# A change to a kernel

A Trainium2 kernel in raw Bass. Each change is traced through the code before it is run; then its result is given, and at the end why.

## The inputs

From the reference program:

~~~python
D_MODEL = 1024
BATCH = 1
SEQ = 512
DEPTH = 2
N_MIXERS = 2
N_LAYERS_A = (DEPTH + 1) // 2
N_LAYERS_B = DEPTH // 2
MLA_HEADS = 8
QK_NOPE = 128
QK_ROPE = 64
V_DIM = 128
Q_LORA = 384
KV_LORA = 256
ROPE_THETA = 10000.0
SWA_HEADS = 16
SWA_KV_HEADS = 4
SWA_HEAD_DIM = 64
WINDOW = 128
D_FF = 4 * D_MODEL
BLOCK_Q = 128
EPS = 1e-6
DEPTH_2 = 1
HEAD_DIM = 64
HEADS_PER_GROUP = 4
DILATED_GROUPS = ((128, 1), (512, 4), (2048, 16))
N_GROUPS = len(DILATED_GROUPS)
N_ATTN_HEADS = N_GROUPS * HEADS_PER_GROUP
ATTN_WIDTH = N_ATTN_HEADS * HEAD_DIM
ATTN_OUT_WIDTH = HEADS_PER_GROUP * HEAD_DIM
ROT_DIM = HEAD_DIM // 4
ROPE_THETA_2 = 500000.0
BLOCK = 128
POOL_WINDOWS = (2, 4, 8, 16)
POOL_GROUP_WIDTH = 128
POOL_WIDTH = len(POOL_WINDOWS) * POOL_GROUP_WIDTH
N_BRANCHES = 2
IN_WIDTH = 3 * ATTN_WIDTH + POOL_WIDTH + N_BRANCHES * D_MODEL
D_FF_2 = 2816
RMS_EPS = 1e-6
_drawn_inputs = setup_inputs
def setup_inputs(seed=0):
    out = dict(first_inputs(seed))
    for name, value in second_inputs(seed + 1).items():
        if name != "x":
            out[name + "_2"] = value
    return out
def setup_inputs(seed=0):
    import zlib
    import numpy as np
    out = dict(_drawn_inputs(seed))
    spreads = {}
    factors = {'g_mix': 5.706,
     'mla_g_q': 8.0,
     'mla_g_kv': 8.0,
     'swa_b_qkv': 8.0,
     'swa_sinks': 15.22,
     'swa_b_o': 8.0,
     'ffn1_norm_2': 6.457,
     'mix_norm_2': 6.213,
     'pool_scale_2': 18.306,
     'ffn2_norm_2': 25.495,
     'final_norm_2': 7.423}
    for name, (base, spread) in spreads.items():
        noise = np.random.default_rng([zlib.crc32(name.encode()), seed]).standard_normal(out[name].shape)
        drawn = base * np.exp(spread * noise) if base else spread * noise
        out[name] = __import__('jax').numpy.asarray(drawn.astype(out[name].dtype))
    for name, factor in factors.items():
        out[name] = (out[name] * factor).astype(out[name].dtype)
    return out
~~~

## The kernel

This version passes the check below. Parts that the changes do not touch are left out, as marked.

~~~python
import concourse.bass as bass
from concourse import mybir
from contextlib import ExitStack
S = 512
D = 1024
F32 = mybir.dt.float32
F32R = mybir.dt.float32r
I32 = mybir.dt.int32
ALU = mybir.AluOpType
ACT = mybir.ActivationFunctionType
AX = mybir.AxisListType
EPS = 1e-6
KB = 1024
# ... lines 14 to 17 left out
HALF = (slice(0, 256), slice(256, 512))
# ... lines 19 to 24 left out
class Queues:
# ... lines 26 to 28 left out
    def _add(self, eng, sem, by, fn, waits):
# ... lines 30 to 33 left out
        self.q[eng].append((flat(waits), fn, sem, by))
        return tok
    def act(self, fn, *waits):
        return self._add("act", "act", 1, fn, waits)
    def dve(self, fn, *waits):
        return self._add("dve", "dve", 1, fn, waits)
    def pe(self, fn, *waits, sig=False):
        return self._add("pe", "pe" if sig else None, 1, fn, waits)
    def pool(self, fn, *waits):
        return self._add("pool", "pool", 1, fn, waits)
    def dma(self, sem, out, in_, *waits, eng="sp"):
        return self._add(eng, sem, 16, lambda e: e.dma_start(out, in_), waits)
    def now(self, *engs):
        return [(e, self.n[e]) for e in engs]
# ... lines 48 to 59 left out
        self.ids, self.at, self.rel, self.busy = list(range(n)), 0, [None] * n, set()
    def only(self, *ids):
        self.ids, self.at = list(ids), 0
    def next(self):
        return self.ids[self.at % len(self.ids)]
    def take(self):
        for _ in self.ids:
            i = self.next()
            self.at += 1
            if i not in self.busy:
                return i
        assert False, "no slot is free"
def bass_two_blocks(nc, A, out):
    Q = Queues()
    act, dve, pe, pool, dma, now = Q.act, Q.dve, Q.pe, Q.pool, Q.dma, Q.now
    ctx = ExitStack()
    with ctx:
# ... lines 77 to 83 left out
        def sb(shape, dt, offset):
            names[0] += 1
            return nc.alloc_sbuf_tensor_at(f"t{names[0]}", shape, dt, offset=offset)
# ... lines 87 to 91 left out
        AR = place(66 * KB + 512)
# ... lines 93 to 100 left out
        o_st = place(80 * 4)
# ... lines 102 to 105 left out
        X = sb([128, 8, S], F32, o_x)
# ... lines 107 to 110 left out
        RT = sb([128, S], F32, o_r)
# ... lines 112 to 115 left out
        ident, causal, rot = CONST[:, 0, :], CONST[:, 1, :], CONST[:, 2, :]
# ... lines 117 to 119 left out
        MOD = sb([128, 2, 48], F32, o_mod)
        GS = sb([128, 4, 8], F32, o_gs)
        ST = sb([128, 64], F32, o_st)
        PS = ctx.enter_context(nc.psum_tensor("PS", [128, 8, 512], F32))
        tmps = Ring(NTMP)
        banks = Ring(8)
# ... lines 126 to 131 left out
        POS = sb([128, S], I32, AR + 20 * KB)
        PA = sb([128, S], F32, AR + 22 * KB)
        PB = sb([128, S], F32, AR + 24 * KB)
        PC = sb([128, S], F32, AR + 26 * KB)
        PD = sb([128, S], F32, AR + 28 * KB)
        COS = sb([128, S], F32, AR + 62 * KB)
        SIN = sb([128, S], F32, AR + 64 * KB)
# ... lines 139 to 171 left out
        t_vec = dma("vec", POS[:, :], A["positions"].to_broadcast([128, S]), eng="act")
        def col(name, j=0, k=1):
            return VEC[:, rows[name] + j:rows[name] + j + k]
        invf = VEC[:, 115:116]
# ... lines 176 to 183 left out
        banks.rel[b] = [t_e, t_silu]
        t = dve(lambda e: e.memset(TMP[0][:, 0:128], 1.0))
        t_ones = dve(lambda e: e.tensor_copy(ONESR[:, :], TMP[0][:, 0:128]), t)
        tmps.rel[0] = t_ones
# ... lines 188 to 192 left out
        t_cols = []
        mod_tok = {}
# ... lines 195 to 216 left out
        def take_tmp():
            for _ in range(NTMP):
                i = tmps.take()
                if tmps.rel[i] != "held":
                    break
            rel, tmps.rel[i] = tmps.rel[i], "held"
            assert rel != "held"
            return i, TMP[i], rel
# ... lines 225 to 350 left out
        def ahead():
            if state["split"] < len(plan):
                if plan[state["split"]]["kind"] == "a" or w_ring.rel[w_ring.next()] != "held":
                    split()
# ... lines 355 to 361 left out
        w_in, w_out = wt(A["w_in_2"][0]), wt(A["w_out_2"][0])
# ... lines 363 to 380 left out
        def square(name, w, cols=2, per=512, ks=(4, 4), k0=0):
            for n in range(cols):
                k = k0
                for kt in ks:
                    weight(name, w[:, k:k + kt, n * per:(n + 1) * per], kt, per)
                    k += kt
# ... lines 387 to 436 left out
        def qk_plan(a):
            for c in (768, 0):
                w = w_in[:, :, c:c + 768].rearrange("p k (g a c) -> p k g a c", a=2, c=128)
# ... lines 440 to 447 stand in the diff
        for n in range(2):
            square("ga", w_in[:, :, 2816 + 512 * n:3328 + 512 * n], cols=1)
            if n == 0:
                weight("pw", w_pool, 4, 128)
            weight("ba", w_ba[:, :, 512 * n:512 * n + 512], 2, 512)
            square("gp", w_in[:, :, 3840 + 512 * n:4352 + 512 * n], cols=1)
            weight("bp", w_bp[:, :, 512 * n:512 * n + 512], 4, 512)
        square("out", w_out)
        glu_plan(A["ffn2_w1_2"][0], A["ffn2_w3_2"][0], A["ffn2_w2_2"][0])
        for _ in range(NRAW):
# ... lines 458 to 465 stand in the diff
            pe(lambda e: e.matmul(o, wh, xh, start=first, stop=False), waits)
            pe(lambda e: e.matmul(o, wh, xl, start=False, stop=False))
            return pe(lambda e: e.matmul(o, wl, xh, start=False, stop=last), sig=sig)
        def linear(name, nunits, outs, xs, evac, swap=False, halves=False, mid=None, frees_h=False):
# ... lines 470 to 491 stand in the diff
                            else:
                                t = mm3(o, wh, wl, xh, xl, first, last, waits, sig)
# ... lines 494 to 505 stand in the diff
                    if hf == len(parts) - 1:
                        done(it, t)
        x_tok = [[None, None] for _ in range(8)]
        h_tok = [[None, None] for _ in range(8)]
        h_rel = [None, None]
        ssq_rel, ssq_t = [None, None], [None, None]
        ssq2_rel, ssq2_t = [None, None], [None, None]
        r_rel = [None, None]
        SSQ2 = sb([128, S], F32, AR + 64 * KB)
        def x_at(j, cs):
            return [x_tok[j][i] for i in hs(cs)]
        adds = []
        def add_up():
            while adds:
                adds.pop(0)()
        def sumsq(j, src, t, cs=FULL, acc=SSQ, acc_t=ssq_t, rel_t=ssq_rel, scale=1.0, on=dve):
            if j == 0:
                new = act(lambda e: e.activation(acc[:, cs], src, ACT.Square, scale=scale), t,
                          [rel_t[i] for i in hs(cs)])
                for i in hs(cs):
                    acc_t[i] = new
                return
            i, tm, rel = take_tmp()
            ts = act(lambda e: e.activation(tm[:, cs], src, ACT.Square, scale=scale), t, rel)
            def add():
                new = on(lambda e: e.tensor_tensor(acc[:, cs], acc[:, cs], tm[:, cs], ALU.add), ts,
                          [acc_t[f] for f in hs(cs)])
                tmps.rel[i] = new
                for f in hs(cs):
                    acc_t[f] = new
            adds.append(add)
        def rsqrt(src, t, n, dst, cs, after):
            i, tm, rel = take_tmp()
            t = dve(lambda e: e.tensor_scalar(tm[:, cs], src, 1.0 / n, EPS, ALU.mult, ALU.add), t, rel)
            t_read = t
            t = act(lambda e: e.activation(tm[:, cs], tm[:, cs], ACT.Sqrt), t)
            t = dve(lambda e: e.reciprocal(dst[:, cs], tm[:, cs]), t, after)
            tmps.rel[i] = t
            return t_read, t
        def rstd(n, cs=FULL):
            add_up()
            b = banks.take()
            t = pe(lambda e: e.matmul(PS[:, b, cs], ones, SSQ[:, cs], start=True, stop=True),
                   [ssq_t[i] for i in hs(cs)], t_ones, banks.rel[b], sig=True)
            for i in hs(cs):
                ssq_rel[i] = t
            banks.rel[b], t = rsqrt(PS[:, b, cs], t, n, RT, cs, [r_rel[i] for i in hs(cs)])
            return t
        def normed(cs, gain, shift, t_r, t_mod, R=RT, rel=r_rel):
            held = {}
            after = [h_rel[i] for i in hs(cs)]
            for j in range(9):
# ... lines 558 to 570 left out
                if j >= 1:
# ... lines 572 to 577 left out
                    else:
                        tl = dve(lambda e, p=p, tm=tm: e.scalar_tensor_tensor(HLO[:, p, cs], tm[:, cs], shift(p),
# ... lines 580 to 584 left out
        def modulation(l, v):
            while not ((l, v) in mod_tok and (l, v + 1) in mod_tok):
                if late:
                    late.pop(0)[1]()
                else:
                    split()
            return [mod_tok[(l, v)], mod_tok[(l, v + 1)]]
        def plain_norm(name):
            return lambda hf: normed(HALF[hf], lambda j: col(name, j), None, rstd(D, HALF[hf]), None)
        def mod_norm(l, part):
            v = 3 * part
            t_mod = modulation(l, v)
            return lambda hf: normed(HALF[hf], lambda j: GS[:, 2 * l + part, j:j + 1],
                                     lambda j: MOD[:, l, 8 * v + j:8 * v + j + 1], rstd(D, HALF[hf]), t_mod)
        def hx(k, n, cs):
            return HHI[:, k, cs], HLO[:, k, cs], [h_tok[k][i] for i in hs(cs)]
        def hx_tok(k, n, cs):
            ts = slice(n * 128, n * 128 + 128)
            return HHI[:, k, ts], HLO[:, k, ts], h_tok[k][n // 2]
        def two_parts(hi, lo, src, t, *after):
            th = act(lambda e: e.activation(hi, src, ACT.Copy), t, after)
            tl = dve(lambda e: e.tensor_tensor(lo, src, hi.bitcast(F32), ALU.subtract), t, th, after)
            return [th, tl]
        def add_x(j, o, scale, t, t_scale, cs, stats=True):
            t = dve(lambda e: e.scalar_tensor_tensor(X[:, j, cs], o, scale, X[:, j, cs], ALU.mult, ALU.add),
                    t, x_at(j, cs), t_scale)
            for i in hs(cs):
                x_tok[j][i] = t
            add_up()
            if stats:
                sumsq(j, X[:, j, cs], t, cs)
            return t
        four = [(0, 128), (128, 128), (256, 128), (384, 128)]
        three = four[:3]
        def closing(norm):
            return dict(halves=True, mid={(1, 0, 1): lambda: norm(0)})
        def opening(norm):
            return dict(halves=True, mid={(0, 0, 1): lambda: norm(1)})
# ... lines 623 to 640 stand in the diff
            th = act(lambda e: e.activation(dst[a, :], src[a, :], ACT.Copy), t, after)
            tl = dve(lambda e: e.tensor_tensor(dst[b, :], src[a, :], dst[a, :].bitcast(F32), ALU.subtract), t, th,
                     after)
            return [th, tl]
        def doubled(hi, lo, src, e_half, t, *after):
# ... lines 646 to 650 left out
            tl = dve(lambda e: e.tensor_tensor(lo[a, :], src[a, :], hi[a, :].bitcast(F32), ALU.subtract), t, out, after)
            out += [tl, act(lambda e: e.activation(lo[b, :], lo[a, :].bitcast(F32), ACT.Copy), tl, after)]
            return out
        def masked_max(P, src, mask, st, t, *waits, first=-3.0e38):
# ... lines 655 to 672 left out
        t_cols.append(dve(lambda e, b=b: e.tensor_copy(VEC[:, 0:115], PS[:, b, 0:115]), t))
        t_cols.append(dve(lambda e, b=b: e.tensor_copy(MOD[:, :, :].rearrange("p l v -> p (l v)"), PS[:, b, 128:224]), t))
        banks.rel[b] = t_cols[1]
        late.pop(0)[1]()
        split()
        split()
        t_r = rstd(D)
        settle(True)
        TWO_PI = 6.283185307179586
        C1, C2 = 6.28125, 0.0019350051879882812
# ... lines 683 to 714 stand in the diff
        QRS = sb([128, 4, S], F32R, AR + 32 * KB)
        CQH = sb([128, 3, S], F32R, AR + 40 * KB)
        CQL = sb([128, 3, S], F32R, AR + 46 * KB)
# ... lines 718 to 721 left out
        KRH = sb([128, S], F32R, o_ssq)
        KRL = sb([128, S], F32R, o_r)
        def low_rank(n, gain, hi, lo, width, toks):
            held = []
            def evac(m, o, t, cs):
                if cs != HALF[1]:
                    held.append([*take_tmp(), []])
                i, tm, rel, ts = held[m]
                t = act(lambda e: e.activation(tm[:, cs], o, ACT.Copy), t, rel)
                ts.append(t)
# ... lines 732 to 741 stand in the diff
                    r_rel[0] = r_rel[1] = t1
                    tt = two_parts(hi[:, j, :], lo[:, j, :], tm[:, :], t1, t_arena)
                    tmps.rel[i] = tt
                    toks.append(tt)
            return evac, scale_of, norm
# ... lines 747 to 765 stand in the diff
                out = []
                for e_half in range(2):
                    h = 2 * p + e_half
                    qr_tok[h] = stacked(QRS[:, h % 4, :], tm, e_half, t, t_arena)
                    out += qr_tok[h]
                return out
            def evac(n, o, t, cs):
                if n == 0:
                    return rotated(o, t, COS[:, :], SIN[:, :], rot, t_tab, then)
                h = 2 * p + n - 1
                qn_tok[h] = two_parts(QNH[:, h % 4, :], QNL[:, h % 4, :], o, t, t_arena)
# ... lines 777 to 786 stand in the diff
            it = use("ukv")
            for hh in range(4):
                h = 4 * hb + hh
                b = banks.take()
# ... lines 791 to 811 left out
        SPOS = {3: (0, 0, 512), 2: (1, 0, 384), 0: (2, 0, 256), 1: (2, 256, 256)}
        POFF = [0, 128, 384, 768]
# ... lines 814 to 818 left out
        def m_scores(h):
            st = ST[:, 16 * (h % 4):16 * (h % 4) + 16]
            P = PBUF[PSLOT[h]]
# ... lines 822 to 853 left out
        def m_soft(h):
            st = ST[:, 16 * (h % 4):16 * (h % 4) + 16]
            P = PBUF[PSLOT[h]]
# ... lines 857 to 862 left out
        def m_turn(h):
            P = PBUF[PSLOT[h]]
            tl = {}
            for j in (0, 1, 3, 2):
                bk, c = TPOS[j]
                for i in range(j, 4):
                    t = pe(lambda e, bk=bk, c=c, i=i, j=j: e.transpose(
                        PS[:, bk, c + (i - j) * 128:c + (i - j) * 128 + 128],
                        P[:, POFF[i] + j * 128:POFF[i] + j * 128 + 128], ident), banks.rel[bk], soft[h][i],
                        sig=(i == 3))
# ... lines 873 to 880 left out
        def m_values(h):
# ... lines 882 to 890 left out
            for i, tm, t in pt_of[h].values():
                tmps.rel[i] = tpv
            banks.rel[ob] = tpv
        def m_out(h):
            ob = 6 + h % 2
            o_tok[h] = banks.rel[ob] = two_parts(HHI[:, h, :], HLO[:, h, :], PS[:, ob, :], banks.rel[ob])
        ZERO = GS[:, 0, 0:1]
# ... lines 898 to 912 stand in the diff
                m_out(h - 1)
            for nxt in ((2,), (3,), (4, 5), (6,), (7,), (), (), ())[h]:
                m_scores(nxt)
            if h == 4:
                ssq_rel[:] = r_rel[:] = now("pe") * 2
            m_values(h)
            ahead()
# ... lines 920 to 928 left out
        norm = mod_norm(0, 1)
# ... lines 930 to 940 left out
        def ff(l, norm, closing_norm, extra=None):
# ... lines 942 to 944 left out
                    def evac(n, o, t, cs, n2=n2):
                        i, tm, rel = take_tmp()
                        ta = act(lambda e: e.activation(tm[:, cs], o, ACT.Relu), t, rel)
                        td = dve(lambda e: e.tensor_tensor(tm[:, cs], tm[:, cs], tm[:, cs], ALU.mult), ta)
                        tmps.rel[i] = hidden(q % 2, 4 * n2 + n, tm, td, cs)
                        return ta
# ... lines 951 to 953 left out
                    def evac(n, o, t, cs, n2=n2):
                        j = 4 * n2 + n
                        t = add_x(j, o, MOD[:, l, 40 + j:41 + j], t, mod_tok[(l, 5)], cs, q == 3)
                        if extra and q == 3:
                            extra(j, cs, t)
                        return t
# ... lines 960 to 971 left out
            def go():
                box["norm"] = make()
                return box["norm"]
# ... lines 975 to 977 left out
        t_arena = now("pe", "act", "dve")
        QS = sb([128, 16, S], F32R, AR)
# ... lines 980 to 983 left out
        BT = [sb([128, 512], F32, o_r), sb([128, 512], F32, o_ssq)]
# ... lines 985 to 988 left out
        GB = sb([128, 8], F32, o_acc + 3 * KB + 128)
# ... lines 990 to 993 left out
        def q_evac(half):
            def evac(n, o, t, cs):
                out = []
                for e_half in range(2):
                    h = 8 * half + 2 * n + e_half
                    a, b = slice(64 * e_half, 64 * e_half + 64), slice(64 - 64 * e_half, 128 - 64 * e_half)
                    src, bias, d = o[a, :], col("bq", h)[a, :], QS[:, h, cs]
                    th = act(lambda e, d=d, a=a, src=src, bias=bias: e.activation(d[a, :], src, ACT.Identity, bias=bias),
                             t, t_arena, t_cols)
                    tl = dve(lambda e, d=d, a=a, b=b, src=src, bias=bias: e.scalar_tensor_tensor(
                        d[b, :], src, bias, d[a, :].bitcast(F32), ALU.add, ALU.subtract), t, th, t_arena, t_cols)
                    sq_tok.setdefault(h, []).extend([th, tl])
                    out += [th, tl]
                return out
            return evac
        linear("qkv", 2, list(four), hx, q_evac(0), **opening(box["norm"]))
# ... lines 1010 to 1015 stand in the diff
            for k in range(8):
                it = (ia, ib)[k // 4]
                cs = slice(128 * n, 128 * n + 128)
                t = mm3(PS[:, b, :], it["hi"][:, k % 4, cs], it["lo"][:, k % 4, cs], HHI[:, k, :], HLO[:, k, :],
                        k == 0, k == 7, [it["ready"], h_tok[k], banks.rel[b] if k == 0 else None], k == 7)
            i, tm, rel = take_tmp()
            t = act(lambda e, n=n, b=b, tm=tm: e.activation(tm[:, :], PS[:, b, :], ACT.Identity, bias=col("bk", n)),
# ... lines 1023 to 1028 left out
        for t4 in range(4):
# ... lines 1030 to 1042 left out
        def s_scores(h):
            g, bk = h // 4, 2 * (h % 2)
            slope = 2.0 ** (-8.0 * (h + 1) / 16)
            B, T = SB2[h % 3], BT[h % 2]
# ... lines 1047 to 1081 left out
        def s_turn(h):
            B = SB2[h % 3]
            pt2_of[h] = []
            for bk, lo, hi in ((4, 0, 4), (5, 4, 7)):
# ... lines 1086 to 1094 left out
                else:
                    t2 = dve(lambda e, bk=bk, c=c, tm=tm: e.tensor_copy(tm[:, 0:c], PS[:, bk, 0:c]), t, rel)
# ... lines 1097 to 1099 left out
        def s_values(h):
            g = h // 4
            ob, off = 6 + (h // 2) % 2, 64 * (h % 2)
            for m, (n, w, kb) in enumerate(SPAIRS):
                i, tm, t = pt2_of[h][m // 4]
                tv = pe(lambda e, n=n, m=m, kb=kb, tm=tm, w=w: e.matmul(
                    PS[off:off + 64, ob, 128 * n:128 * n + 128], SV[:, kb, 64 * g:64 * g + 64],
                    tm[:, 128 * (m % 4):128 * (m % 4) + 128], start=(m == 0 or w == 0), stop=(m == 0 or w == 1)),
                    t, banks.rel[ob], sv_tok[kb], sig=(m == 6))
            for i, tm, t in pt2_of[h]:
                tmps.rel[i] = tv
            if h % 2:
                banks.rel[ob] = tv
        def s_out(j):
            ob = 6 + j % 2
            o_tok[j] = banks.rel[ob] = two_parts(HHI[:, j, :], HLO[:, j, :], PS[:, ob, :], banks.rel[ob], t_h)
# ... lines 1116 to 1118 left out
        banks.only(4, 5, 6, 7)
        s_soft(0)
        linear("qkv", 2, list(four), hx, q_evac(1))
        banks.only(*range(8))
        t_h = now("pe")
        for h in range(16):
# ... lines 1125 to 1160 stand in the diff
            b = banks.take()
            t = pe(lambda e: e.matmul(PS[:, b, cs], ones, SSQ2[:, cs], start=True, stop=True), ssq2_t[hf],
                   banks.rel[b], sig=True)
            i, tm, rel = take_tmp()
# ... lines 1165 to 1180 stand in the diff
                ta = act(lambda e: e.activation(tm[:, cs], PS[:, b1, cs], ACT.Silu), t1, rel)
                td = dve(lambda e: e.tensor_tensor(tm[:, cs], tm[:, cs], PS[:, b3, cs], ALU.mult), ta, t3)
                banks.rel[b1], banks.rel[b3] = ta, td
                banks.busy.difference_update((b1, b3))
                tmps.rel[i] = hidden(i_hid, j, tm, td, cs)
# ... lines 1186 to 1211 left out
            def down(blk):
                for n2 in range(2):
                    last = closing(closing_norm) if blk == 2 and n2 else {}
                    linear("w2", 2, list(four), hid(blk % 2),
# ... lines 1216 to 1221 stand in the diff
                if blk == 1:
# ... lines 1223 to 1229 stand in the diff
        DKL = sb([128, 6, S], F32R, AR + 24 * KB)
        DV = sb([128, 4, 768], F32, AR + 36 * KB)
        DM = sb([128, 10, 128], F32, AR + 48 * KB)
# ... lines 1233 to 1242 left out
        def qk(a, kind):
            def then_of(g):
                def then(tm, t, cs):
                    out = []
                    for e_half in range(2):
                        s = 2 * g + e_half
                        if kind == "q":
                            tt = stacked(DQ[:, s, cs], tm, e_half, t, t_arena)
                            dq_tok.setdefault((a, s), []).extend(tt)
                        else:
                            tt = doubled(DKH[:, s, cs], DKL[:, s, cs], tm, e_half, t, t_arena)
                            dk_tok.setdefault((a, s), []).extend(tt)
                        out += tt
                    return out
# ... lines 1257 to 1259 left out
        def v_evac(c, w):
            def evac(n, o, t, cs):
                tv = act(lambda e: e.activation(DV[:, n, c:c + w], o, ACT.Copy), t, t_arena)
                dv_tok.setdefault(n, []).append(tv)
                return tv
            return evac
# ... lines 1266 to 1268 left out
        TALL = PS[:, 3:6, :].rearrange("p n k -> p (n k)")
# ... lines 1270 to 1304 left out
        def d_soft(s):
            B = SB3[s % 4]
# ... lines 1307 to 1312 left out
        def d_turn(s):
            bl = blocks(s % 4)
            B = SB3[s % 4]
            n = len(bl)
            pt3_of[s] = []
            for q in range(-(-n // 4)):
# ... lines 1319 to 1324 left out
                src = TALL[:, 128 * c0:128 * c1]
                if q == 1:
                    t2 = dve(lambda e, tm=tm, w=w, src=src: e.tensor_copy(tm[:, 0:w], src), t, rel)
                else:
                    t2 = act(lambda e, tm=tm, w=w, src=src: e.activation(tm[:, 0:w], src, ACT.Copy), t, rel)
# ... lines 1330 to 1332 left out
        def d_values(s):
# ... lines 1334 to 1338 left out
            for c, (g, kb) in enumerate(bl):
                vc = 64 * (4 * g + j)
                _, tm, t = pt3_of[s][c // 4]
                tv = pe(lambda e, c=c, kb=kb, vc=vc, tm=tm: e.matmul(
                    o, DV[:, kb, vc:vc + 64], tm[:, 128 * (c % 4):128 * (c % 4) + 128], start=(c == 0),
                    stop=(c == len(bl) - 1)), t, banks.rel[ob], dv_tok[kb], sig=(c == len(bl) - 1))
            for idx, _, _ in pt3_of[s]:
# ... lines 1346 to 1354 stand in the diff
        d_soft(0)
        banks.only(3, 4, 5, 6)
        linear("v2", 1, [(0, 256)] * 4, hx_tok, v_evac(512, 256), swap=True)
        PZ = sb([128, 2, 16 + S], F32, AR + 4 * KB)
        DH = sb([128, 4, S], F32R, AR + 9 * KB)
        DL = sb([128, 4, S], F32R, AR + 17 * KB)
        CNT = sb([128, 4, S], F32, AR + 25 * KB)
# ... lines 1362 to 1390 stand in the diff
                t_pz.extend(now("pe", "act", "dve"))
                t_pz.append(dma("cnt", CNT[:, :, :], A["k_cnt"].to_broadcast([128, 4, S]), list(t_pz), eng="pool"))
# ... lines 1393 to 1412 stand in the diff
            it = use("pw")
            for g in range(4):
                b = banks.take()
                t = mm3(PS[:, b, :], it["hi"][:, g, :], it["lo"][:, g, :], DH[:, g, :], DL[:, g, :], True, True,
                        [it["ready"], d_tok[g], banks.rel[b]], True)
                i, tm, rel = take_tmp()
                t1 = dve(lambda e, g=g, b=b, tm=tm: e.tensor_scalar(tm[:, :], PS[:, b, :], col("pool_scale", g), None,
# ... lines 1420 to 1426 left out
        for n2 in range(2):
# ... lines 1428 to 1434 left out
            def gp_evac(n, o, t, cs):
                i, tm, rel = take_tmp()
                ta = act(lambda e: e.activation(tm[:, :], o, ACT.Sigmoid), t, rel)
                gp[n] = (i, tm, ta)
                return ta
            def bp_evac(n, o, t, cs, n2=n2):
                j = 4 * n2 + n
                i, tm, ta = gp[n]
                t1 = dve(lambda e: e.tensor_tensor(tm[:, :], tm[:, :], o, ALU.mult), t, ta)
                t2 = dve(lambda e: e.tensor_tensor(tm[:, :], tm[:, :], GA[n][:, :], ALU.add), t1, a_tok[n])
                ga_rel[n] = t2
                m_tok[j] = two_parts(MH[j][:, :], ML[j][:, :], tm[:, :], t2, t_pool)
                tmps.rel[i] = m_tok[j]
# ... lines 1448 to 1453 stand in the diff
            linear("bp", 1, list(four), lambda k, n, cs: (YH[:, k, :], YL[:, k, :], y_tok[k]), bp_evac)
        ssq_rel[:] = r_rel[:] = h_rel[:] = now("pe") * 2
        def m_x(k, n, cs):
            return MH[k][:, cs], ML[k][:, cs], m_tok[k]
        norm = plain_norm("ffn2_norm")
        for n2 in range(2):
            linear("out", 2, list(four), m_x, lambda n, o, t, cs: add_x(4 * n2 + n, o, 1.0, t, None, cs),
                   **(closing(norm) if n2 else {}))
        OUT = sb([128, 4, D], F32, AR + 32 * KB)
        def last_norm(hf):
            cs = HALF[hf]
            t_r = rstd(D, cs)
# ... lines 1466 to 1470 left out
        for hf in range(2):
            if hf:
                last_norm(1)
            for t4 in (2 * hf, 2 * hf + 1):
                t_o = []
                for jb in range(2):
# ... lines 1477 to 1481 left out
                    dst = OUT[:, t4, 512 * jb:512 * jb + 512]
# ... lines 1483 to 1520 left out
    rot = np.zeros((128, 128), f)
# ... lines 1522 to 1530 left out
    invf = (f(10000.0) ** (-np.arange(32, dtype=f) / f(32))).astype(f)[p % 32][:, None]
# ... lines 1532 to 1570 left out
~~~

## The check

Each version is built for the chip and then run in the instruction-level simulator with its race detector on. The run must end, and the outputs must be finite and agree with the reference within bounds. A version can fail by a data race, a semaphore race, a deadlock, NaN or inf, wrong values, a read of memory that it has not written, or a refusal by the build. The simulator fills memory that was never written with NaN and refuses most reads of bytes that still belong to an earlier tile. The race detector takes semaphore waits and drains, with what follows from them, as order. Queue order serves between TensorE's matmuls and transposes, except in the row-tile case below; on another engine it does not order a compute instruction's write after an earlier compute instruction's read, whatever the distance. It also counts as data races, when nothing orders them, two engines on one PSUM bank and 32-partition quadrant, reads included; two matmuls from different row tiles of one tiling mode into one bank and quadrant; and two Pool instructions in which different Q7 cores both read or both write the same 16 partitions, the cores being counted from each operand's start partition. A wait on an engine's compute instruction covers its earlier compute instructions. Most reads of SBUF or PSUM bytes last written under another tensor's name are refused, padding included.

## Change 1, to the kernel above

~~~diff
--- before.py
+++ after.py
@@ -440,8 +440,8 @@
                 for u in range(2):
                     weight("qk", w[:, 4 * u:4 * u + 4, :, a, :], 4, 384)
                     plan[-1]["split3"] = True
+        square("v", w_in[:, :, 1536:2048], cols=1)
         qk_plan(0)
-        square("v", w_in[:, :, 1536:2048], cols=1)
         weight("v2", w_in[:, :, 2048:2304], 8, 256)
         qk_plan(1)
         square("pz", w_in[:, :, 2304:2816], cols=1)
@@ -458,8 +458,12 @@
             load()
         later = []
         def flush():
+            work, later[:] = later[:], []
+            for go in work:
+                go()
+        def flush_all():
             while later:
-                later.pop(0)()
+                flush()
         def hs(cs):
             return [i for i in range(2) if cs == FULL or cs == HALF[i]]
         def mm3(o, wh, wl, xh, xl, first, last, waits, sig):
@@ -470,22 +474,26 @@
             its = []
             parts = HALF if halves else (FULL,)
             for hf, cs in enumerate(parts):
-                bk = [banks.take() for _ in outs]
-                banks.busy.update(bk)
+                tiles = [n for n in range(len(outs)) if not (swap and halves) or n // 2 == hf]
+                bk = {}
+                for n in tiles:
+                    bk[n] = banks.take()
+                    banks.busy.add(bk[n])
                 k0 = 0
                 for u in range(nunits):
                     if hf == 0:
                         its.append(use(name))
                     it = its[u]
                     last_unit = u == nunits - 1
-                    for n, (c, w) in enumerate(outs):
+                    for n in tiles:
+                        c, w = outs[n]
                         o = PS[:, bk[n], 0:w] if swap else PS[:, bk[n], cs]
                         for k in range(it["kt"]):
                             xh, xl, tx = xs(k0 + k, n, cs)
                             wh, wl = it["hi"][:, k, c:c + w], it["lo"][:, k, c:c + w]
                             end = k == it["kt"] - 1
                             waits = [it["ready"], tx, banks.rel[bk[n]] if u == 0 and k == 0 else None]
-                            sig = end and (last_unit or n == len(outs) - 1)
+                            sig = end and (last_unit or n == tiles[-1])
                             first, last = u == 0 and k == 0, last_unit and end
                             if swap:
                                 t = mm3(o, xh, xl, wh, wl, first, last, waits, sig)
@@ -494,12 +502,12 @@
                         flush()
                         if last_unit:
                             banks.rel[bk[n]] = evac(n, o, t, cs)
-                            if n == len(outs) - 1:
+                            if n == tiles[-1]:
                                 add_up()
                             banks.busy.discard(bk[n])
                         if mid and (hf, u, n) in mid:
                             mid[(hf, u, n)]()
-                        if last_unit and n == len(outs) - 1 and frees_h:
+                        if last_unit and n == tiles[-1] and frees_h:
                             for i in hs(cs):
                                 h_rel[i] = t
                     k0 += it["kt"]
@@ -623,18 +631,20 @@
         def rotated(o, t, cosv, sinv, rotm, t_tab, then, cs=FULL):
             i, tm, rel = take_tmp()
             ta = act(lambda e: e.activation(tm[:, cs], o, ACT.Copy), t, rel)
-            def rest():
+            def turn():
                 b2 = banks.take()
+                banks.busy.add(b2)
                 tp = pe(lambda e: e.matmul(PS[:, b2, cs], rotm, tm[:, cs], start=True, stop=True), ta, banks.rel[b2],
                         t_tab, sig=True)
-                i2, tm2, rel2 = take_tmp()
                 t1 = pool(lambda e: e.tensor_tensor(tm[:, cs], tm[:, cs], cosv, ALU.mult), ta, tp, t_tab)
-                t2 = dve(lambda e: e.tensor_tensor(tm2[:, cs], PS[:, b2, cs], sinv, ALU.mult), tp, rel2, t_tab)
-                banks.rel[b2] = t2
-                t3 = dve(lambda e: e.tensor_tensor(tm[:, cs], tm[:, cs], tm2[:, cs], ALU.add), t1, t2)
-                tmps.rel[i2] = t3
-                tmps.rel[i] = then(tm[:, cs], t3, cs)
-            later.append(rest)
+                t2 = dve(lambda e: e.tensor_tensor(PS[:, b2, cs], PS[:, b2, cs], sinv, ALU.mult), tp, t_tab)
+                def finish():
+                    t3 = dve(lambda e: e.tensor_tensor(tm[:, cs], tm[:, cs], PS[:, b2, cs], ALU.add), t1, t2)
+                    banks.busy.discard(b2)
+                    banks.rel[b2] = t3
+                    tmps.rel[i] = then(tm[:, cs], t3, cs)
+                later.append(finish)
+            later.append(turn)
             return ta
         def stacked(dst, src, e_half, t, *after):
             a, b = slice(64 * e_half, 64 * e_half + 64), slice(64 - 64 * e_half, 128 - 64 * e_half)
@@ -683,32 +693,34 @@
         C3 = TWO_PI - C1 - C2
         MAGIC = 12582912.0
         t_tab, t_arena = [], []
-        def rope_tables():
-            t_done = []
-            t = dve(lambda e: e.tensor_copy(PA[:, :], POS[:, :]), t_vec)
-            t_ang = dve(lambda e: e.tensor_scalar(PB[:, :], PA[:, :], invf, None, ALU.mult), t)
+        def rope_angles():
+            t = pool(lambda e: e.tensor_copy(PA[:, :], POS[:, :]), t_vec)
+            t_ang = pool(lambda e: e.tensor_scalar(PB[:, :], PA[:, :], invf, None, ALU.mult), t)
             for dst, quarter in ((SIN, 0.0), (COS, 0.25)):
-                t = dve(lambda e, quarter=quarter: e.tensor_scalar(PC[:, :], PB[:, :], 1.0 / TWO_PI, quarter, ALU.mult,
-                                                                   ALU.add), t_ang, t_done)
-                t = dve(lambda e: e.tensor_scalar(PD[:, :], PC[:, :], MAGIC, None, ALU.add), t)
-                t = dve(lambda e: e.tensor_scalar(PC[:, :], PD[:, :], MAGIC, None, ALU.subtract), t)
-                t = dve(lambda e: e.scalar_tensor_tensor(PD[:, :], PC[:, :], -C1, PB[:, :], ALU.mult, ALU.add), t)
-                t = dve(lambda e: e.scalar_tensor_tensor(PA[:, :], PC[:, :], -C2, PD[:, :], ALU.mult, ALU.add), t)
-                t = dve(lambda e: e.scalar_tensor_tensor(PD[:, :], PC[:, :], -C3, PA[:, :], ALU.mult, ALU.add), t)
-                t = dve(lambda e, quarter=quarter: e.tensor_scalar(PA[:, :], PD[:, :], quarter * TWO_PI, 3.1415925,
-                                                                   ALU.add, ALU.min), t)
-                t = dve(lambda e: e.tensor_scalar(PD[:, :], PA[:, :], -3.1415925, None, ALU.max), t)
-                t_done = [act(lambda e, dst=dst: e.activation(dst[:, :], PD[:, :], ACT.Sin), t)]
-            t_tab.extend(t_done)
-            t_arena.extend(now("pe", "dve", "act"))
-        rope_tables()
+                t = pool(lambda e, quarter=quarter: e.tensor_scalar(PA[:, :], PB[:, :], 1.0 / TWO_PI, quarter, ALU.mult,
+                                                                    ALU.add), t_ang)
+                t = pool(lambda e: e.tensor_scalar(PC[:, :], PA[:, :], MAGIC, None, ALU.add), t)
+                t = pool(lambda e: e.tensor_scalar(PA[:, :], PC[:, :], MAGIC, None, ALU.subtract), t)
+                t_n, cur = t, PB
+                for c, out in ((C1, PD), (C2, dst), (C3, PD)):
+                    t = pool(lambda e, c=c: e.tensor_scalar(PC[:, :], PA[:, :], -c, None, ALU.mult), t)
+                    t = pool(lambda e, out=out, cur=cur: e.tensor_tensor(out[:, :], PC[:, :], cur[:, :], ALU.add), t)
+                    cur = out
+                t = pool(lambda e, quarter=quarter: e.tensor_scalar(PC[:, :], PD[:, :], quarter * TWO_PI, 3.1415925,
+                                                                    ALU.add, ALU.min), t)
+                t = pool(lambda e, dst=dst: e.tensor_scalar(dst[:, :], PC[:, :], -3.1415925, None, ALU.max), t)
+                t_tab.append(t)
+        def rope_end():
+            angles = list(t_tab)
+            t_tab[:] = [act(lambda e, T=T: e.activation(T[:, :], T[:, :], ACT.Sin), angles) for T in (SIN, COS)]
+            t_arena.extend(now("pe", "dve", "act", "pool"))
+        rope_angles()
         split()
         split()
-        ahead()
         t_mod = modulation(0, 0)
         for hf in range(2):
+            ahead()
             normed(HALF[hf], lambda j: GS[:, 0, j:j + 1], lambda j: MOD[:, 0, j:j + 1], t_r, t_mod)
-            ahead()
         VV = sb([128, 8, 4, 128], F32, AR)
         QNH = sb([128, 4, S], F32R, AR + 16 * KB)
         QNL = sb([128, 4, S], F32R, AR + 24 * KB)
@@ -732,10 +744,10 @@
                 add_up()
                 sumsq(m, tm[:, cs], t, cs)
                 return t
-            def scale_of():
-                held.append(rstd(width))
+            t_r = []
+            def scale_of(hf):
+                t_r.append(rstd(width, HALF[hf]))
             def norm():
-                t_r = held.pop()
                 for j, (i, tm, _, ts) in enumerate(held):
                     t1 = dve(lambda e, j=j, tm=tm: e.scalar_tensor_tensor(tm[:, :], tm[:, :], gain(j), RT[:, :],
                                                                           ALU.mult, ALU.mult), ts, t_r, ssq_t)
@@ -747,19 +759,23 @@
         cq_tok, ck_tok, kr_tok = [], [], []
         cq_evac, cq_scale, cq_norm = low_rank(3, lambda j: col("g_q", j), CQH, CQL, 384, cq_tok)
         ck_evac, ck_scale, ck_norm = low_rank(2, lambda j: col("g_kv", j), CKH, CKL, 256, ck_tok)
-        linear("dq", 2, list(three), hx, cq_evac, halves=True)
+        linear("dq", 2, list(three), hx, cq_evac, halves=True, mid={(1, 0, 0): rope_end, (1, 0, 2): lambda: cq_scale(0)})
         def kr_then(tm, t, cs):
-            kr_tok.extend(two_parts(KRH[:, :], KRL[:, :], tm, t, ssq_rel, r_rel))
+            kr_tok.extend(two_parts(KRH[:, cs], KRL[:, cs], tm, t, ssq_rel, r_rel))
             return list(kr_tok)
+        kr_later = []
         def dkv_evac(n, o, t, cs):
             if n < 2:
                 return ck_evac(n, o, t, cs)
             add_up()
-            return rotated(o, t, COS[:, :], SIN[:, :], rot, t_tab, kr_then)
+            ta = rotated(o, t, COS[:, cs], SIN[:, cs], rot, t_tab, kr_then, cs)
+            kr_later.append(later.pop())
+            return ta
         def after_dq():
-            cq_scale()
+            cq_scale(1)
             cq_norm()
-        linear("dkv", 2, list(three), hx, dkv_evac, mid={(0, 0, 0): after_dq})
+        linear("dkv", 2, list(three), hx, dkv_evac, halves=True,
+               mid={(0, 0, 1): after_dq, (1, 0, 2): lambda: ck_scale(0)})
         qn_tok, qr_tok = {}, {}
         def uq(p):
             def then(tm, t, cs):
@@ -777,10 +793,10 @@
                 return qn_tok[h]
             linear("uq", 1, [(256, 128), (0, 128), (128, 128)],
                    lambda k, n, cs: (CQH[:, k, :], CQL[:, k, :], cq_tok[k]), evac)
-        kr_rest = later.pop()
-        later.append(ck_scale)
+        kr_turns, later[:] = list(kr_later), []
+        later.append(lambda: ck_scale(1))
         uq(0)
-        later.extend([ck_norm, kr_rest])
+        later.extend([ck_norm, *kr_turns])
         uq(1)
         kn_tok, vv_tok = {}, {}
         for hb in range(2):
@@ -898,15 +914,16 @@
         t_zero = dve(lambda e: e.memset(ZERO, 0.0), now("dve"))
         m_scores(0)
         m_scores(1)
-        banks.only(3, 4, 5, 6)
+        banks.only(3, 4, 5, 6, 0, 1, 2)
         m_soft(0)
         uq(2)
         for h in range(8):
             if h == 2:
                 uq(3)
                 p_rel[2] = now("pe")
+            flush()
             m_turn(h)
-            flush()
+            flush_all()
             if h < 7:
                 m_soft(h + 1)
             if h:
@@ -1010,6 +1027,9 @@
         t_nsink = dve(lambda e: e.tensor_scalar(NSINK[:, :], SINK[:, :], -1.0, None, ALU.mult), t_swa)
         t_gb = dve(lambda e: e.tensor_tensor(GB[:, :], MOD[:, 1, 16:24], col("b_o", 0, 8), ALU.mult), mod_tok[(1, 2)],
                    t_cols, t_swa)
+        for j in range(8):
+            x_tok[j][0] = x_tok[j][1] = pool(lambda e, j=j: e.tensor_scalar(
+                X[:, j, :], X[:, j, :], GB[:, j:j + 1], None, ALU.add), x_tok[j], t_gb, h_tok[j])
         ia, ib = use("qkv"), use("qkv")
         for n in range(2):
             b = banks.take()
@@ -1125,36 +1145,29 @@
             s_turn(h)
             if h < 15:
                 s_soft(h + 1)
-            if h and h % 2 == 0:
-                s_out(h // 2 - 1)
+            if h > 2 and h % 2:
+                s_out((h - 3) // 2)
             if h < 13:
                 s_scores(h + 3)
             if h == 13:
                 ssq_rel[:] = r_rel[:] = now("dve") * 2
-            s_values(h)
+            if h:
+                s_values(h - 1)
             ahead()
+        s_values(15)
         s_out(7)
         def so_evac(n2):
-            def evac(n, o, t, cs):
-                j = 4 * n2 + n
-                i, tm, rel = take_tmp()
-                t = dve(lambda e: e.tensor_scalar(tm[:, cs], o, MOD[:, 1, 16 + j:17 + j], GB[:, j:j + 1], ALU.mult,
-                                                  ALU.add), t, rel, t_gb)
-                t2 = dve(lambda e: e.tensor_tensor(X[:, j, cs], X[:, j, cs], tm[:, cs], ALU.add), t, x_at(j, cs))
-                tmps.rel[i] = t2
-                for f in hs(cs):
-                    x_tok[j][f] = t2
-                add_up()
-                sumsq(j, X[:, j, cs], t2, cs)
-                return t
-            return evac
+            return lambda n, o, t, cs: add_x(4 * n2 + n, o, MOD[:, 1, 16 + 4 * n2 + n:17 + 4 * n2 + n], t,
+                                             mod_tok[(1, 2)], cs)
         linear("so", 2, list(four), ox, so_evac(0))
         norm = mod_norm(1, 1)
         linear("so", 2, list(four), ox, so_evac(1), frees_h=True, **closing(norm))
         def g_final(j):
             return col("g_final", j)
         def weighted(j, cs, t):
-            sumsq(j, X[:, j, cs], t, cs, SSQ2, ssq2_t, ssq2_rel, g_final(j))
+            sumsq(j, X[:, j, cs], t, cs, SSQ2, ssq2_t, ssq2_rel, g_final(j), pool)
+        G2 = sb([128, 8], F32, o_st + 64 * 4)
+        t_g2 = dve(lambda e: e.tensor_tensor(G2[:, :], col("g_final", 0, 8), col("ffn1_norm", 0, 8), ALU.mult), t_cols)
         def final_norm(hf):
             cs = HALF[hf]
             t_r = rstd(D, cs)
@@ -1165,16 +1178,17 @@
             t1 = dve(lambda e: e.tensor_tensor(tm[:, cs], PS[:, b, cs], RT[:, cs], ALU.mult), t, t_r, rel)
             banks.rel[b] = t1
             t2 = dve(lambda e: e.tensor_tensor(tm[:, cs], tm[:, cs], RT[:, cs], ALU.mult), t1)
-            ssq2_rel[hf], t_r2 = rsqrt(tm[:, cs], t2, D, SSQ2, cs, t)
-            tmps.rel[i] = ssq2_rel[hf]
+            tmps.rel[i], t3 = rsqrt(tm[:, cs], t2, D, SSQ2, cs, t)
+            t4 = dve(lambda e: e.tensor_tensor(SSQ2[:, cs], SSQ2[:, cs], RT[:, cs], ALU.mult), t3)
+            normed(cs, lambda j: G2[:, j:j + 1], None, t4, t_g2, SSQ2, ssq2_rel)
+        def first_norm_of_x():
             for j in range(8):
-                x_tok[j][hf] = dve(lambda e, j=j: e.scalar_tensor_tensor(X[:, j, cs], X[:, j, cs], g_final(j),
-                                                                         RT[:, cs], ALU.mult, ALU.mult), t_r,
-                                   x_tok[j][hf], ssq_t[hf], ssq2_t[hf])
-                r_rel[hf] = x_tok[j][hf]
-            normed(cs, lambda j: col("ffn1_norm", j), None, t_r2, None, SSQ2, ssq2_rel)
+                t = dve(lambda e, j=j: e.scalar_tensor_tensor(X[:, j, :], X[:, j, :], g_final(j), RT[:, :], ALU.mult,
+                                                              ALU.mult), x_tok[j], ssq_t, ssq2_t)
+                x_tok[j] = [t, t]
+                r_rel[:] = [t, t]
         ff(1, norm, lambda: final_norm, weighted)
-        def glu(norm, closing_norm):
+        def glu(norm, closing_norm, between=None):
             hid_rel[:] = [now("pe", "dve", "act")] * 2
             def evac(i_hid, j, b1, b3, t1, t3, cs):
                 i, tm, rel = take_tmp()
@@ -1216,6 +1230,8 @@
                            lambda n, o, t, cs: add_x(4 * n2 + n, o, 0.5, t, None, cs, blk == 2), **last)
                 hid_rel[blk % 2] = now("pe")
             up(0)
+            if between:
+                between()
             for blk in range(3):
                 if blk < 2:
                     up(blk + 1)
@@ -1223,7 +1239,7 @@
                     h_rel[:] = now("pe") * 2
                 down(blk)
         norm = plain_norm("mix_norm")
-        glu(final_norm, norm)
+        glu(final_norm, norm, first_norm_of_x)
         t_arena = now("pe", "dve", "act")
         DQ = sb([128, 6, S], F32R, AR)
         DKH = sb([128, 6, S], F32R, AR + 12 * KB)
@@ -1346,9 +1362,10 @@
                 tmps.rel[idx] = tv
             if i == 3 and j % 2:
                 do_tok[a] = banks.rel[ob] = two_parts(OHI[a][:, :], OLO[a][:, :], PS[:, ob, :], tv, ssq_rel, r_rel)
-        linear("qk", 2, list(three), hx, qk(0, "k"), **opening(norm))
+        linear("v", 2, [(0, 512)] * 4, hx_tok, v_evac(0, 512), swap=True, **opening(norm))
+        linear("qk", 2, list(three), hx, qk(0, "k"))
         linear("qk", 2, list(three), hx, qk(0, "q"))
-        linear("v", 2, [(0, 512)] * 4, hx_tok, v_evac(0, 512), swap=True)
+        flush_all()
         d_scores(0)
         d_scores(1)
         d_scores(2)
@@ -1362,29 +1379,34 @@
         d_tok = {}
         pz_rel = [None]
         t_pz = []
+        PZC = sb([128, 4, S], F32, AR + 17 * KB)
+        pz_tok = {}
         def pz_evac(n, o, t, cs):
-            i, tm, rel = take_tmp()
-            p0 = act(lambda e: e.activation(tm[:, :], o, ACT.Copy), t, rel)
-            cur = act(lambda e: e.activation(PZ[:, 0, 16:16 + S], tm[:, :], ACT.Copy), p0, pz_rel, t_pz)
+            pz_tok[n] = act(lambda e: e.activation(PZC[:, n, :], o, ACT.Copy), t, t_pz)
+            return pz_tok[n]
+        def pz_pool(n):
+            cur = act(lambda e: e.activation(PZ[:, 0, 16:16 + S], PZC[:, n, :], ACT.Copy), pz_tok[n], pz_rel, t_pz)
             for step in range(n + 1):
                 w = 1 << step
                 src, dst = step % 2, 1 - step % 2
-                cur = dve(lambda e, w=w, src=src, dst=dst: e.tensor_tensor(
+                cur = pool(lambda e, w=w, src=src, dst=dst: e.tensor_tensor(
                     PZ[:, dst, 16:16 + S], PZ[:, src, 16:16 + S], PZ[:, src, 16 - w:16 - w + S], ALU.add), cur, t_pz,
                     pz_rel)
             fin = (n + 1) % 2
             i2, tm2, rel2 = take_tmp()
-            t1 = dve(lambda e: e.tensor_tensor(tm2[:, :], PZ[:, fin, 16:16 + S], CNT[:, n, :], ALU.mult), cur, t_pz,
-                     rel2)
+            t1 = pool(lambda e: e.tensor_tensor(tm2[:, :], PZ[:, fin, 16:16 + S], CNT[:, n, :], ALU.mult), cur, t_pz,
+                      rel2)
             pz_rel[0] = t1
-            t2 = dve(lambda e: e.tensor_tensor(tm2[:, :], tm2[:, :], tm[:, :], ALU.subtract), t1, p0)
-            tmps.rel[i] = t2
-            d_tok[n] = two_parts(DH[:, n, :], DL[:, n, :], tm2[:, :], t2, t_pz)
-            tmps.rel[i2] = d_tok[n]
-            return p0
+            t2 = pool(lambda e: e.tensor_tensor(tm2[:, :], tm2[:, :], PZC[:, n, :], ALU.subtract), t1, pz_tok[n])
+            late_pz.append((n, i2, tm2, t2))
+        late_pz = []
+        def pz_parts():
+            for n, i2, tm2, t2 in late_pz:
+                d_tok[n] = two_parts(DH[:, n, :], DL[:, n, :], tm2[:, :], t2, t_pz)
+                tmps.rel[i2] = d_tok[n]
         for s in range(16):
             if s == 5:
-                banks.only(3, 4, 5, 7)
+                banks.only(3, 4, 5, 7, 0, 1, 2)
                 linear("qk", 2, list(three), hx, qk(1, "k"))
                 linear("qk", 2, list(three), hx, qk(1, "q"))
             if s == 13:
@@ -1393,20 +1415,24 @@
                 t_pz.append(dve(lambda e: e.memset(PZ[:, :, 0:16], 0.0), t_pz))
                 banks.only(0, 1, 2, 6)
                 linear("pz", 2, list(four), hx, pz_evac)
-            flush()
+            flush_all()
             d_turn(s)
             if s < 15:
                 d_soft(s + 1)
             if s < 13:
                 d_scores(s + 3)
-            d_values(s)
+            if s:
+                d_values(s - 1)
+        d_values(15)
+        for n in range(4):
+            pz_pool(n)
         banks.only(*range(8))
         YH = sb([128, 4, S], F32R, AR + 33 * KB)
         YL = sb([128, 4, S], F32R, AR + 41 * KB)
         MH = [sb([128, S], F32R, AR + (49 + 2 * j) * KB) for j in range(8)]
         ML = [sb([128, S], F32R, AR + (9 + 2 * j) * KB) for j in range(8)]
         GA = [sb([128, S], F32, AR + (25 + 2 * n) * KB) for n in range(4)]
-        t_att = now("pe", "dve", "act")
+        t_att = now("pe", "dve", "act", "pool")
         ga_rel = [None] * 4
         y_tok, m_tok = {}, {}
         def pool_out():
@@ -1448,6 +1474,7 @@
                 return t1
             linear("ga", 2, list(four), hx, ga_evac)
             if n2 == 0:
+                pz_parts()
                 t_pool.extend(pool_out())
             linear("ba", 1, list(four), lambda k, n, cs: (OHI[k][:, :], OLO[k][:, :], do_tok[k]), ba_evac)
             linear("gp", 2, list(four), hx, gp_evac)
~~~

### Trace

1. Hunks in order.
 - Plan: `square("v", ...)` moves ahead of `qk_plan(0)`.
 - `flush` runs one generation of `later`; `flush_all` is new.
 - `linear`: `tiles` replaces the full range of `outs`, and `bk` becomes a dict.
 - `rotated`: split into `turn` and `finish`, sine product kept in bank b2.
 - `rope_tables` becomes `rope_angles` on Pool plus `rope_end` on ACT (PA to PD, SIN, COS).
 - `scale_of(hf)`; dq and dkv with half-wise mids; `kr_turns`.
 - Mixer heads: ring (3,4,5,6,0,1,2), `flush_all`.
 - Pool adds GB into X; `so_evac` uses `add_x`.
 - `s_values` and `s_out` delayed.
 - G2, `final_norm`, `first_norm_of_x`, `between`.
 - `v` opens the third mixer; ring (3,4,5,7,0,1,2); PZC, `pz_pool`, `pz_parts`; `d_values` delayed; `t_att` gains pool.

2. Plan against use. Consumption is now v, qk k, qk q, v2, then qk k, qk q at s = 5, and pz at 13. The plan gives v (2 units), `qk_plan(0)` (c = 768 then 0), v2, `qk_plan(1)`, pz. The orders agree.

3. `linear` with swap and halves: `n // 2 == hf` gives tiles 0,1 then 2,3. `opening` keys its mid on (0,0,1), and tile 1 exists in half 0, so `norm(1)` is called. Tiles 2,3 wait on `h_tok[k][n // 2]` = half 1, issued by then. Without swap all tiles are listed, as before. `sig` at `tiles[-1]` provides the token for `done`.

4. Does a two-stage `rotated` always finish before its result is used? uq has three tiles: evac 0 queues `turn`, tile 1 flushes it, tile 2 flushes `finish`, so `qr_tok` is set on return. For uq(1), tile 0 runs `ck_norm` and two kr turns, tile 1 runs their finishes and the new turn, tile 2 its finish. qk leaves [finish b, turn c]; the next linear's flushes take them, and `flush_all()` precedes both `d_scores(0)` and `d_turn(5)`. `later[:] = []` after dkv drops nothing: each kr turn was popped and nothing else was queued.

5. Operands in `rotated`: `PS[:, b2, cs]` times `sinv`, then `tm` plus `PS`. Each has one PSUM input, and the write is fp32. The Trainium skill's PSUM page allows a VectorE instruction one tensor input from PSUM and 4-byte writes. Pool touches only tm and cosv in SBUF. t1 overwrites tm after `tp` has read it; t3 waits t1 and t2. b2 is busy until `finish`, and its release is t3.

6. Banks. uq(2) takes 3,4,5 and its turn 6. If nothing unseen takes a bank, uq(3) at h = 2 takes 0,1,2 and its turn 3. SPOS places scores in 0 to 2. Their release lines are left out, but heads 2 and 3 were scored earlier, and linear waits `banks.rel`. At s = 5: linear takes 3,4,5, turns 7 then 0; the next linear 1,2,3, turns 4, 5, 7, with 0 for the last. The lines of `d_scores` are left out; at s = 13 the passing code already takes 0,1,2 straight after the last score, so its releases must be recorded in `banks.rel`.

7. `rope_angles`. t_ang reads PA; the first PA write waits t_ang. In quarter 2 PA is written waiting only on t_ang, while quarter 1 read PA in its C3 multiply. Is that a write after an unordered read? The C3 add waits that multiply, and this wait stands earlier on Pool's queue, so the read has completed. PC's next write waits the new PA write, whose count covers quarter 1's last PC read. `out`, `cur`, `c` and `dst` are bound as defaults. The angle is PB − n·C1 − n·C2 − n·C3 as before, with dst as the middle buffer.

8. `rope_end` runs at (1,0,0) of dq, before any reader of `t_tab`; Sin waits both Pool results. `t_arena` gains pool, so QNL over PB waits for Pool. cq_norm, the first arena writer printed after it, runs in dkv. What Pool's early start could meet in AR+22 KB onwards is set in left-out lines; POS beside it is loaded without waits.

9. Low-rank halves. `cq_scale(0)` at (1,0,2) follows half 0's last `add_up`. `after_dq` at dkv (0,0,1) calls `cq_scale(1)` and `cq_norm`, both before dkv's first evac at u = 1 writes SSQ. `ck_scale(0)` waits r_rel from `cq_norm`. `held[m]` is created at HALF[0] and indexed at HALF[1]. KRH over SSQ and KRL over RT are written in the finishes, after `ck_norm` set r_rel and `ck_scale(1)` set ssq_rel. Temps peak near ck 2, kr 2 and one more; NTMP is left out, and the old form also held two per rotation.

10. Pool's `X + GB`. Could it overtake `norm(1)`'s read of X? That norm was issued inside the preceding qkv linear, and the add waits both halves of `h_tok[j]`, which follow the X read, and through the rstd the squares too. GB waits t_gb. `add_x` waits x_tok, which is this Pool token. gate·o + gate·b is unchanged.

11. `s` loop: pair j is whole after `s_values(2j+1)` at h = 2j+2; `s_out(j)` runs at 2j+3; the next user of that bank, `s_values(2j+4)`, comes at 2j+5 and waits its release. `s_values(15)` then `s_out(7)` close the tail.

12. `final_norm`. rstd calls `add_up`, so the SSQ2 matmul waits the last Pool add. SSQ2 becomes r2, then t4 multiplies by RT. h = X·g_final·ffn1·r1·r2 matches the old result. G2 occupies o_st bytes 256 to 288 of the 320 placed; any other tenant is left out, but G2 is issued after `so`'s add_x waits on PE.

13. `first_norm_of_x` overwrites X on DVE, waiting x_tok, ssq_t, ssq2_t, none of which is `normed`'s read. Are the reads unordered? up(0)'s last `td` waits t3, whose matmuls waited h_tok for all k of half 1; earlier tds cover half 0. Those waits stand on the same DVE queue ahead of the X write, so the reads are complete. The ACT squares come in through ssq2_t. RT's value is ordered by t1's wait on t_r, also earlier on that queue. `between()` precedes `down(0)`, so add_x sees the normed X.

14. Pooling. PZC (AR+17 KB, 8 KiB) lies exactly on DL, row for row. PZC[n]'s last reader is t2 on Pool; DL[n] is written in `two_parts` after t2, so no read finds another name. Is PZC clear of live data at s = 13? It lies on DKH/DKL bytes; `d_scores(15)` was issued at s = 12 and `t_pz` takes PE, ACT and DVE. Late `d_values` read DV at AR+36 KB, beyond CNT's end at 33 KB. The PZ ping-pong chains through `cur`, and n+1's first copy waits pz_rel. GA lies over CNT; `t_att` now has Pool, taken after `pz_pool`. ga_evac's own lines are left out.

15. Delayed `d_values`: at most 3 + 3 temps are held between d_turn and release, or 3 plus two rotations at s = 5. NTMP is the open count here. The ob lines are left out, but the ring's 7 at s = 5 and 6 at s = 13 agree with steps 0–7 in bank 6 and 8–15 in 7, which the delay by one does not cross at those points.

16. Weighing. Every wait names an instruction already emitted, so no cycle arises. The riskiest new access is the late X write in `first_norm_of_x`, closed by `td`'s wait on `t3` earlier on the DVE queue. Among what remains open are the temp count and the unseen bank releases. No printed line leads to a failure, so a pass is expected.

Verdict before the run: it passes the check (chance of passing: 77 in 100).

### Result

The version passed the check.

## Why change 1 passed

A near version failed with a data race:

~~~text
RaceCondition: Single-core race (core 0)
WRITE(t122_170) without proper synchronization with prior op READ(t99_147) which is Pool instruction #89, but this WRITE is only synchronized with Pool instructions through #83.
Prior Instruction I-19410 :  PL TensorTensor wait:S[s_pool]>=75 out=[dt.float32@t15_63_set:[[512, 128], [1, 512]]] in=[dt.float32@t96_144_set+16:[[1056, 128], [1, 512]], dt.float32@t99_147_set+1536:[[2048, 128], [1, 512]]] op=AluOpType.mult  update:S[s_pool]++1
[cut]
~~~

From that version to this one (the hunks that bear on the fault; 6 others are left out):

~~~diff
--- before.py
+++ after.py
@@ -1426,5 +1433,5 @@
         ML = [sb([128, S], F32R, AR + (9 + 2 * j) * KB) for j in range(8)]
         GA = [sb([128, S], F32, AR + (25 + 2 * n) * KB) for n in range(4)]
-        t_att = now("pe", "dve", "act")
+        t_att = now("pe", "dve", "act", "pool")
         ga_rel = [None] * 4
         y_tok, m_tok = {}, {}
~~~

The likeliest place to break was the storage of `CNT`. `CNT` is 8 KiB at `AR + 25 * KB`, and `GA` puts four 2 KiB tiles on the same bytes. `pz_pool` now reads `CNT` on Pool, where the earlier kernel read it on DVE. `t_att = now("pe", "dve", "act", "pool")`, taken after all four `pz_pool` calls, makes the token cover those reads.

The near version had `t_att = now("pe", "dve", "act")`. Its message names a Pool multiply reading `t99_147` at element offset 1536. With rows of 2048 elements, that is row 3 of `CNT`, read by `pz_pool(3)` at `AR + 31 * KB`. Counting the `sb` calls from `t96_144` as `PZ`, `t122_170` is `GA[3]`, at the same address. The write was ordered only through Pool #83, while the read is #89.

The kernel before the change was safe because that multiply ran on DVE, which `t_att` already named.

The rule is the check's and the message's: a write needs a semaphore path after an earlier read on another engine. That `ga_evac` waits `t_att` is likely; its lines are left out. The passing run settles nothing about the chip.

The trace in hindsight. The forecast was right. Step 14 decided it: "GA lies over CNT; t_att now has Pool, taken after pz_pool" is the pair in the near version's message. Step 16 ranked the X write in `first_norm_of_x` higher; the near version's run shows the `GA` write as a real break.



Steps 6, 8, 9, 13, 14 and 15 lean on left-out lines: bank releases, the other arena tenants, `NTMP`, the body of `up`, `ga_evac` and the `ob` lines. The pass settles, for the simulator, the temp count, the bank releases and the early Pool start on the arena.

To carry over. When reads of a buffer move to another engine, find every tile later placed on the same bytes and check that the token its writers wait on, such as a `now(...)` list, names the new engine and is taken after the last such read, or that other waits already put the writers after that read.
